# A change to a kernel

A Trainium2 kernel in raw Bass. Each change is traced through the code before it is run; then its result is given, and at the end why.

## The inputs

From the reference program:

~~~python
D_MODEL = 1024
BATCH = 1
SEQ = 256
DEPTH = 2
HEAD_DIM = 64
N_HEADS = 4
BRANCH_WIDTH = N_HEADS * HEAD_DIM
N_BRANCHES = 4
Q_BLOCK = 128
RMS_EPS = 1e-6
DSW_PATTERNS = ((128, 1), (512, 4), (2048, 16))
MLA_Q_RANK = 192
MLA_KV_RANK = 128
MLA_NOPE_DIM = 64
MLA_ROPE_DIM = 32
MLA_V_DIM = 64
ROPE_THETA = 10000.0
NSA_CMP_BLOCK = 32
NSA_CMP_STRIDE = 16
NSA_CMP_HIDDEN = 128
NSA_SEL_BLOCK = 64
NSA_TOP_N = 16
NSA_WINDOW = 512
NSA_KV_DIM = 64
NSA_FORCE_SCORE = 1e9
N_ALIBI_HEADS = 8
D_IN = sum(w for _, w in IN_SPLITS)
N_MIXERS = 2
N_ATTN_LAYERS = (DEPTH + 1) // 2
N_RWKV_LAYERS = DEPTH // 2
DA_HEADS = 8
DA_HEAD_DIM = D_MODEL // (2 * DA_HEADS)
DA_QBLOCK = 128
RMS_EPS_2 = 1e-5
RW_HEAD = 64
RW_HEADS = D_MODEL // RW_HEAD
RW_DECAY_LORA = max(32, int(round(1.8 * D_MODEL ** 0.5 / 32)) * 32)
RW_AAA_LORA = max(32, int(round(1.8 * D_MODEL ** 0.5 / 32)) * 32)
RW_MV_LORA = max(32, int(round(1.3 * D_MODEL ** 0.5 / 32)) * 32)
RW_GN_EPS = 64e-5
MOE_GROUPS = 4
def setup_inputs(seed=0):
    out = dict(first_inputs(seed))
    for name, value in second_inputs(seed + 1).items():
        if name != "x":
            out[name + "_2"] = value
    return out
def setup_inputs(seed=0):
    import zlib
    import numpy as np
    out = dict(_drawn_inputs(seed))
    spreads = {}
    factors = {'mla_q_norm': 7.563,
     'mla_kv_norm': 4.418,
     'nsa_b1': 8.0,
     'nsa_b2': 6.786,
     'b_merge': 8.0,
     'attn_subln_g_2': 6.259,
     'rw_w1_2': 8.0,
     'rw_w2_2': 8.0,
     'rw_a0_2': 5.66,
     'rw_k_k_2': 8.0,
     'rw_k_a_2': 7.034,
     'rw_lnx_g_2': 22.492,
     'rw_lnx_b_2': 24.318,
     'moe_rg_b_2': 8.0,
     'moe_re_b_2': 8.0}
    for name, (base, spread) in spreads.items():
        noise = np.random.default_rng([zlib.crc32(name.encode()), seed]).standard_normal(out[name].shape)
        drawn = base * np.exp(spread * noise) if base else spread * noise
        out[name] = __import__('jax').numpy.asarray(drawn.astype(out[name].dtype))
    for name, factor in factors.items():
        out[name] = (out[name] * factor).astype(out[name].dtype)
    return out
~~~

## The kernel

This version passes the check below. Parts that the changes do not touch are left out, as marked.

~~~python
import math
from contextlib import ExitStack
import numpy as np
import concourse.bass as bass
from concourse import mybir
F = mybir.dt.float32
ALU = mybir.AluOpType
ACT = mybir.ActivationFunctionType
AX = mybir.AxisListType.X
ADD, SUB, MUL, MAX, MIN = ALU.add, ALU.subtract, ALU.mult, ALU.max, ALU.min
P = 128
S = 256
D = 1024
NT = 2
KT = 8
L1 = 2
RING = 4
MORE = 3
# ... lines 19 to 22 left out
ALPHA = 4.0 ** 0.25
# ... lines 24 to 36 left out
        for tt in range(NT):
# ... lines 38 to 40 left out
    per_tile("bc", np.stack([np.where(dist >= 0, -sl_c[h] * dist, NEG) for h in HORD]))
    per_tile("cz", np.stack([causal] * 4))
# ... lines 43 to 47 left out
    for tt in range(NT):
# ... lines 49 to 82 left out
class Queue:
    def __init__(self, name, sem, chained):
        self.name, self.sem, self.chained = name, sem, chained
        self.items, self.n, self.first = [], 0, []
    def add(self, fn, waits=(), inc=1, chain=None):
        waits = list(waits) + self.first
        self.first = []
        if (self.chained if chain is None else chain) and self.n:
            waits.append((self.sem, self.n))
        self.items.append((fn, waits, self.sem if inc else None, 1))
        self.n += 1 if inc else 0
        return (self.sem, self.n)
    def dma(self, out, in_, sem, waits=()):
        self.items.append((lambda e: e.dma_start(out, in_), list(waits) + self.first, sem, 16))
        self.first = []
    def last(self):
        return (self.sem, self.n)
    def ago(self, k):
        return (self.sem, self.n - k)
    def wait_for(self, eng, waits, seen):
        for w in waits:
# ... lines 104 to 107 left out
            if v > seen.get(id(s), 0) and not (s is self.sem and not self.chained):
# ... lines 109 to 122 left out
    def emit(self, eng, items=None, seen=None):
        seen = {} if seen is None else seen
        for fn, waits, sem, by in self.items if items is None else items:
            self.wait_for(eng, waits, seen)
            if by is None:
                flag = eng.value_load(fn, min_val=0, max_val=1)
                a, b = dict(seen), dict(seen)
                with eng.If(flag != 0):
                    self.emit(eng, sem[0], a)
                with eng.Else():
                    self.emit(eng, sem[1], b)
# ... lines 134 to 136 left out
            if sem is not None:
                ins.then_inc(sem, by)
class Chunk:
    def __init__(self, ap, tok):
        self.ap, self.tok, self.free = ap, tok, None
def program(nc, T, out, stop=None, dump=None):
    tabs = tables()
    with ExitStack() as ctx:
        def sb(name, w, parts=P):
            return ctx.enter_context(nc.sbuf_tensor(name, [parts, w], F))[:, :]
        def sem(name):
            return ctx.enter_context(nc.semaphore(name))
        V = Queue("vector", sem("sv"), True)
        A = Queue("scalar", sem("sa"), True)
        G = Queue("gpsimd", sem("sg"), True)
        M = Queue("tensor", sem("sm"), False)
        W = Queue("sync", sem("sw"), False)
        queues = (V, A, G, M, W)
        psum = [ctx.enter_context(nc.psum_tensor(f"ps{i}", [P, 1024], F))[:, :] for i in range(4)]
        pfree = [[] for _ in range(4)]
        pnext = [0]
        def ps():
            i = pnext[0] % 4
            pnext[0] += 1
            return i, psum[i]
        def tt(q, o, a, b, op, *w, **k):
            return q.add(lambda e: e.tensor_tensor(o, a, b, op), w, **k)
        def ts(q, o, a, s1, s2, op0, op1, *w, **k):
            if op1 is None:
                return q.add(lambda e: e.tensor_scalar(o, a, s1, None, op0), w, **k)
            return q.add(lambda e: e.tensor_scalar(o, a, s1, s2, op0, op1), w, **k)
        def stt(o, a, s, b, op0, op1, *w, **k):
            return V.add(lambda e: e.scalar_tensor_tensor(out=o, in0=a, scalar=s, in1=b, op0=op0, op1=op1), w, **k)
        def red(o, a, op, *w, **k):
            return V.add(lambda e: e.tensor_reduce(o, a, AX, op), w, **k)
        def rec(o, a, *w, **k):
            return V.add(lambda e: e.reciprocal(o, a), w, **k)
        def cp(q, o, a, *w, **k):
            if q is A:
                return q.add(lambda e: e.activation(o, a, ACT.Copy), w, **k)
            return q.add(lambda e: e.tensor_copy(o, a), w, **k)
        def act(o, a, f, *w, bias=None, scale=1.0, acc=None, **k):
            kw = {"scale": scale}
            if bias is not None:
                kw["bias"] = bias
            if acc is not None:
                kw["accum_out"] = acc
            return A.add(lambda e: e.activation(o, a, f, **kw), w, **k)
        def ms(q, o, v, *w):
            return q.add(lambda e: e.memset(o, v), w)
        def mm(lst, *w):
            tok = None
            for n, (o, l, r, s0, s1) in enumerate(lst):
                end = n == len(lst) - 1
                tok = M.add(lambda e, o=o, l=l, r=r, s0=s0, s1=s1:
                            e.matmul(o, l, r, start=s0, stop=s1, skip_group_check=True),
                            w if n == 0 else (), inc=1 if end else 0)
            return tok
        def tr(lst, *w):
            tok = None
            for n, (o, i, idt) in enumerate(lst):
                end = n == len(lst) - 1
                tok = M.add(lambda e, o=o, i=i, idt=idt: e.transpose(o, i, idt), w if n == 0 else (),
                            inc=1 if end else 0)
            return tok
        def barrier():
            toks = [q.last() for q in queues if q.n and q is not W]
            for q in (V, A, G, M):
                q.first += [t for t in toks if t[0] is not q.sem]
        def bc(ap, shape):
            return ap.to_broadcast(shape)
        ring = [sb(f"ring{i}", SLOT) for i in range(RING)]
        rsem = [sem(f"sr{i}") for i in range(RING + MORE)]
        rcount = [0] * (RING + MORE)
        rwait = [None] * (RING + MORE)
        order = list(range(RING))
        def lend(aps, waits):
            for m, ap in enumerate(aps):
                ring.append(ap)
                rwait[RING + m] = list(waits)
# ... lines 217 to 220 left out
        def load(*parts):
            k = order.pop(0)
            order.append(k)
            old = rwait[k]
            for j, (dst, src) in enumerate(parts):
# ... lines 226 to 228 left out
                W.dma(dst(ring[k]), src, rsem[k], waits)
                rcount[k] += 16
            rwait[k] = c = Chunk(ring[k], (rsem[k], rcount[k]))
# ... lines 232 to 236 left out
        def load_cols(ap, c0, w):
            c = load((cols(w, ap.shape[0] // P), wsrc(ap, c0, w)))
            c.v = c.ap[:, 0:ap.shape[0] // P * w].rearrange("p (k n) -> p k n", n=w)
            return c
        x = sb("x", 2 * D).rearrange("p (t d) -> p t d", t=NT)
        hb = sb("hb", 2 * D).rearrange("p (t d) -> p t d", t=NT)
        hT = sb("hT", 2 * D).rearrange("p (k s) -> p k s", k=KT)
# ... lines 244 to 247 left out
        def carve(w):
            a = arena[:, apos[0]:apos[0] + w]
            apos[0] += w
            assert apos[0] <= 21900, apos[0]
            return a
        s_c, s_f = sem("s_c"), sem("s_f")
        nload = {id(s_c): 0, id(s_f): 0}
        def start_load(dst, src, s=s_f):
            A.dma(dst, src, s)
            nload[id(s)] += 16
        tab = {}
# ... lines 259 to 269 left out
        rw36 = sb("rw36", 2 * KT * 36).rearrange("p (l k n) -> p l k n", l=2, k=KT)
        lnr = [sb(f"lnr{i}", 2 * D).rearrange("p (a d) -> p a d", a=2) for i in range(1)]
        s_ln = [sem(f"s_ln{i}") for i in range(1)]
        nln = [0]
        lnfree = [None]
        def rows_in(i):
            w = [lnfree[0]] if lnfree[0] else []
            G.dma(lnr[0], T["lrows"][i], s_ln[0], w)
            nln[0] += 16
            return lnr[0], (s_ln[0], nln[0])
        s_x = sem("s_x")
# ... lines 281 to 283 left out
        A.first.append((rsem[1], 16))
# ... lines 285 to 308 left out
        idn = tab["idn"]
# ... lines 310 to 317 left out
        def sml(w):
            if sm_pos[0] + w > 256:
                sm_pos[0] = 0
            o = sm_pos[0]
            sm_pos[0] += w
            return small[:, o:o + w]
        def rms_scale(ss, n, eps, *w):
            t = ts(V, ss, ss, 1.0 / n, eps, MUL, ADD, *w)
            t = act(ss, ss, ACT.Sqrt, t)
            return rec(ss, ss, t)
        def to_T(src, dst, *w, scale=None):
            toks = []
            for half in range(2):
                i, p = ps()
                lst = [(p[:, (k % 4) * 256 + t * P:(k % 4) * 256 + t * P + P],
                        src[:, t, k * P:(k + 1) * P], idn) for k in range(4 * half, 4 * half + 4) for t in range(NT)]
                tok = tr(lst, *w, *pfree[i])
                q = V if half else A
                if scale is None:
                    e = cp(q, dst[:, 4 * half:4 * half + 4, :], p.rearrange("p (k s) -> p k s", k=4), tok)
                else:
                    for k in range(4 * half, 4 * half + 4):
                        pk = p[:, (k % 4) * 256:(k % 4) * 256 + 256]
                        if q is V:
                            e = ts(V, dst[:, k, :], pk, scale(k), None, MUL, None, tok)
                        else:
                            e = act(dst[:, k, :], pk, ACT.Copy, tok, scale=scale(k))
                pfree[i] = [e]
                toks.append(e)
            return toks
# ... lines 348 to 353 left out
        def proj_tok(lhs, rhs, nk, o, c, *w):
            lst = []
            for t in range(NT):
                for k in range(nk):
                    lst.append((o[t], lhs[:, k, t * P:(t + 1) * P], rhs[:, k, c], k == 0, k == nk - 1))
            return mm(lst, *w)
# ... lines 360 to 366 left out
        def scores4(t, score, SL, scale, bias, guard, *w):
            i, p = ps()
            tok = mm(score(p), *w, *pfree[i])
            s_ = Sb[t][:, 0:4 * SL]
            e = stt(s_.rearrange("p (a n) -> p a n", a=2), two(p, 2 * SL), scale,
                    bias.rearrange("p (a n) -> p a n", a=2), MUL, ADD, tok, A.last())
            pfree[i] = [e]
            mx = sml(4)
            red(mx, s_.rearrange("p (u n) -> p u n", u=4), MAX)
            ts(V, mx, mx, -1.0, 1e29 if guard else None, MUL, MIN if guard else None)
            return mx
        def exps4(t, mx, SL, guard):
# ... lines 379 to 381 left out
            for u in range(4):
                act(p4[:, u, :], Sb[t][:, u * SL:(u + 1) * SL], ACT.Exp, e, M.last(), bias=mx[:, u:u + 1],
                    acc=sm[:, u:u + 1])
# ... lines 385 to 389 left out
        def attn4(score, scale, bias, vals, dst, fill, *w):
            got = {}
            for t in (1, 0):
                mx = scores4(t, score(t), P * (t + 1), scale, bias(t), False, *w)
# ... lines 394 to 418 left out
        def dmp(name, ap):
            if dump is not None and name in dump:
                s_ = sem(f"s_d{name}")
# ... lines 422 to 426 left out
        def first_layer(l):
# ... lines 428 to 432 left out
            qT = carve(512).rearrange("p (j s) -> p j s", j=2)
            kT = carve(512).rearrange("p (j s) -> p j s", j=2)
            v = carve(512).rearrange("p (t n) -> p t n", t=NT)
            tmp = carve(1024)
            ss = sml(2)
# ... lines 438 to 461 left out
            def score_qk(q, k, t):
                SL = P * (t + 1)
                def go(p):
                    return [(p[:, hh * 512 + j * SL:hh * 512 + (j + 1) * SL],
                             q[64 * hh:64 * hh + 64, j, t * P:(t + 1) * P],
                             k(hh, j)[:, 0:SL], True, True) for j in range(2) for hh in range(2)]
                return go
            def merge_gate(b, half, dst):
                c = load_cols(T["w_merge"][l, b], 512 * half, 512)
                def step(m):
# ... lines 472 to 476 left out
                    for n in range(2):
                        k = 2 * m + n
                        act(dst[:, k * 256:(k + 1) * 256], p[:, n * 256:(n + 1) * 256], ACT.Sigmoid, tok,
                            bias=vcol("bm", 32 * l + 8 * b + 4 * half + k))
# ... lines 481 to 483 left out
            def fill():
                b, half = gates_left.pop(0)
# ... lines 486 to 517 left out
            rT = carve(256).rearrange("p (k s) -> p k s", k=1)
# ... lines 519 to 523 left out
            ss = sml(4)
# ... lines 525 to 595 left out
            def score_b(t):
                SL = P * (t + 1)
                tk = slice(t * P, (t + 1) * P)
                def go(p):
                    lst = []
                    for j in range(2):
                        for hh in range(2):
                            o = p[:, hh * 512 + j * SL:hh * 512 + (j + 1) * SL]
                            lst.append((o, qT[64 * hh:64 * hh + 64, j, tk], kT[64 * hh:64 * hh + 64, j, 0:SL], True, False))
                            lst.append((o, rT[:, 0, tk], krm[:, 2 * j + hh, 0:SL], False, True))
                    return lst
# ... lines 607 to 689 left out
            got = {}
            for t in (1, 0):
# ... lines 692 to 695 left out
                mx = scores4(t, score_c, 32, 0.125, tab[f"cm{t}"], True, qe, kve)
# ... lines 697 to 764 left out
            i2, p2 = ps()
            tok = mm(lst, V.last(), *pfree[i])
            tok2 = mm([(p2[:, 0:512], tab["upp"], sp[1], True, True)], *pfree[i2])
# ... lines 768 to 788 left out
            for b in range(4):
                cb = load_cols(T["w_branch"][l, b], 0, D)
                for half in range(2):
                    i2, p2 = ps()
                    tok2 = proj_T(cb.v, yT[b], 2, [(p2[:, n * 256:(n + 1) * 256], slice((4 * half + n) * P, (4 * half + n + 1) * P))
                                                   for n in range(4)], cb.tok, A.last(), *pfree[i2])
                    cb.free = M.last()
                    if b < 3:
                        sg = sgates[b][:, 1024 * half:1024 * half + 1024]
                    else:
                        sg = sg3[half]
                    e = tt(V, sg, sg, p2, MUL, tok2)
                    pfree[i2] = [e]
                    m3 = sgates[0][:, 1024 * half:1024 * half + 1024]
                    if b:
                        lnfree[0] = tt(V, m3, m3, sg, ADD)
                if b == 0:
                    sg3 = [tmp, Pb[1]]
                    for half in range(2):
                        step = merge_gate(3, half, sg3[half])
# ... lines 809 to 811 left out
            for half in range(2):
                c = load_cols(T["w_out"][l], 512 * half, 512)
                i, p = ps()
                o = p.rearrange("p (t n) -> p t n", t=NT)
                tok = proj_tok(mT, c.v, KT, [o[:, t, :] for t in range(NT)], slice(0, 512), c.tok, V.last(), *pfree[i])
                c.free = M.last()
                xs = x[:, :, 512 * half:512 * half + 512]
# ... lines 819 to 821 left out
            first_layer(l)
            if stop == f"l{l}":
                break
        def final_norm():
            r, rt = rows_in(0)
            ss = sml(2)
            for t in range(NT):
                act(hb[:, t, :], x[:, t, :], ACT.Square, acc=ss[:, t:t + 1])
# ... lines 830 to 853 stand in the diff
            kT = carve(2048).rearrange("p (h s) -> p h s", h=8)
            v = carve(2048).rearrange("p (t n) -> p t n", t=NT)
            o = carve(2048).rearrange("p (t n) -> p t n", t=NT)
            oT = carve(2048).rearrange("p (k s) -> p k s", k=KT)
            for buf in (Sb, Pb, PTb):
                buf[:] = [carve(512), carve(1024)]
            tmp = carve(256)
            wq = T["attn_w_qkv_2"][0]
            xe = to_T(x, hT, V.last())
            lam = sml(4)
            for n in range(2):
                tt(V, tmp[:, 0:64], rrow("lam", 64, 128 * n), rrow("lam", 64, 128 * n + 64), MUL)
                red(lam[:, n:n + 1], tmp[:, 0:64], ADD)
            act(lam[:, 0:2], lam[:, 0:2], ACT.Exp, V.last())
            tt(V, lam[:, 2:3], lam[:, 1:2], lam[:, 0:1], SUB, A.last())
            lneg = carve(1)
# ... lines 870 to 894 stand in the diff
                    return [(p[:, cc * 512 + hl * SL:cc * 512 + (hl + 1) * SL],
                             qT[64 * cc:64 * cc + 64, 2 * g + hl, t * P:(t + 1) * P],
                             kT[64 * cc:64 * cc + 64, 2 * g + hl, 0:SL], True, True)
                            for hl in range(2) for cc in range(2)]
# ... lines 899 to 905 stand in the diff
                sums4(ri, tok, False)
                ts(V, ri[:, 2:4], ri[:, 2:4], lneg, None, MUL, None)
                s4 = Sb[t][:, 0:4 * SL].rearrange("p (u n) -> p u n", u=4)
                tt(V, s4, p4, bc(ri.unsqueeze(2), [P, 4, SL]), MUL)
                a = Sb[t][:, 0:2 * SL]
                e = tt(V, a, a, Sb[t][:, 2 * SL:4 * SL], ADD)
                i, p = ps()
                tok = tr([(p[:, n * P:(n + 1) * P], a[:, n * P:(n + 1) * P], idn) for n in range(2 * (t + 1))],
                         e, *pfree[i])
                pt = PTb[t][:, 0:2 * SL]
                e = cp(A, pt, p[:, 0:2 * SL], tok)
                pfree[i] = [e]
                i, p = ps()
                lst = []
                for hl in range(2):
                    for s in range(t + 1):
                        n = hl * (t + 1) + s
                        h = 2 * g + hl
                        lst.append((p[:, hl * P:(hl + 1) * P], pt[:, n * P:(n + 1) * P], v[:, s, h * P:(h + 1) * P], s == 0, s == t))
                tok = mm(lst, e, *pfree[i])
# ... lines 926 to 962 stand in the diff
            gl, el = lo[:, :, 0:4], lo[:, :, 4:36]
            ex = carve(64).rearrange("p (t n) -> p t n", t=NT)
            eq = carve(64).rearrange("p (t n) -> p t n", t=NT)
            k1 = carve(64).rearrange("p (t n) -> p t n", t=NT)
            mx, gp, ix, m1, m2 = (carve(2) for _ in range(5))
            def col(a, n):
                return bc(a.unsqueeze(2), [P, 2, n])
            def first_of(dst, val, n, iota, m):
                tt(V, eq[:, :, 0:n], val, col(m, n), ALU.is_ge)
                ts(V, eq[:, :, 0:n], eq[:, :, 0:n], -1000.0, 1000.0, MUL, ADD)
                tt(V, eq[:, :, 0:n], eq[:, :, 0:n], bc(iota.unsqueeze(1), [P, 2, n]), ADD)
                red(ix, eq[:, :, 0:n], MIN)
                tt(V, dst, bc(iota.unsqueeze(1), [P, 2, n]), col(ix, n), ALU.is_equal)
            red(mx, gl, MAX)
            g4 = ex[:, :, 0:4]
            tt(V, g4, gl, col(mx, 4), SUB)
            act(g4, g4, ACT.Exp, V.last())
            red(gp, g4, ADD, A.last())
            rec(gp, gp)
            oh = carve(8).rearrange("p (t n) -> p t n", t=NT)
            first_of(oh, gl, 4, tab["iog"], mx)
            ts(V, oh, oh, -2 * NEG, NEG, MUL, ADD)
            oh8 = bc(oh.rearrange("p t g -> p (t g)").unsqueeze(2), [P, 8, 8])
# ... lines 986 to 990 left out
            red(m1, em, MAX)
            o1 = k1
            first_of(o1, em, 32, tab["ioe"], m1)
            e2 = carve(64).rearrange("p (t n) -> p t n", t=NT)
            stt(e2.rearrange("p t n -> p (t n)"), o1.rearrange("p t n -> p (t n)"), 2 * NEG, em.rearrange("p t n -> p (t n)"), MUL, ADD)
            red(m2, e2, MAX)
            o2 = ex
            first_of(o2, e2, 32, tab["ioe"], m2)
            tt(V, m2, m2, m1, SUB)
            act(m2, m2, ACT.Exp, V.last())
            ts(V, m1, m2, 1.0, None, ADD, None, A.last())
            rec(m1, m1)
# ... lines 1003 to 1008 left out
        def moe(l, lni):
            apos[0] = 0
            acc = mT.rearrange("p k s -> p (k s)").rearrange("p (t d) -> p t d", t=NT)
# ... lines 1012 to 1016 left out
            xe = [carve(1024) for _ in range(2)]
            ogT = [carve(256) for _ in range(2)]
            oh, og = carve(256), carve(256)
            scratch = apos[0]
            gu = [carve(512), carve(512)]
            hs_ = [carve(256).rearrange("p (k n) -> p k n", k=4) for _ in range(2)]
            sg = [carve(256).rearrange("p (k n) -> p k n", k=4) for _ in range(2)]
            yb = carve(1024)
            end = apos[0]
            apos[0] = scratch
            hid = [carve(1024), carve(1024)]
            dsg = carve(1024)
# ... lines 1029 to 1037 stand in the diff
                      (p[:, 32:64], tab["one"], sel[:, 0, :], False, True),
                      (p[:, 64:96], tab["one"], sel[:, 0, :], True, False),
                      (p[:, 64:96], tab["one"], sel[:, 1, :], False, True)], V.last(), *pfree[i])
            ts(V, pos, sel, -1000.0, 1000.0, MUL, ADD)
            tt(V, pos, pos, p[:, 0:64].rearrange("p (t n) -> p t n", t=NT), ADD, tok)
            cnt = sml(16)
            red(cnt, p[:, 64:96].rearrange("p (q a) -> p q a", a=2), MAX)
            pfree[i] = [V.last()]
            ts(V, cnt, cnt, CAP + 0.5, None, ALU.is_gt, None)
# ... lines 1047 to 1050 left out
            def places(pr, *w):
                pr = min(pr, E // 2 - 1)
                e2 = slice(2 * pr, 2 * pr + 2)
                tt(V, oh4, bc(pos[:, :, e2].unsqueeze(3), [P, 2, 2, CAP]),
                   bc(tab["ios"].unsqueeze(1).unsqueeze(1), [P, 2, 2, CAP]), ALU.is_equal, *w)
                tt(V, og4, oh4, bc(gates[:, :, e2].unsqueeze(3), [P, 2, 2, CAP]), MUL)
            def gather(pr, buf, buf2, *w):
# ... lines 1058 to 1060 left out
                tok2 = tr([(buf2[:, t * P:(t + 1) * P], og[:, t * P:(t + 1) * P], idn) for t in range(NT)])
                d = xe[pr % 2]
                cp(A, d[:, 0:512], buf[:, 0:512], tok)
                cp(V, d[:, 512:1024], buf[:, 512:1024], tok)
                cp(A, ogT[pr % 2], buf2[:, 0:256], tok2)
                places(pr + 1, tok2)
            places(0)
            gather(0, psum[0], psum[1], V.last())
            for pr in range(E // 2):
# ... lines 1070 to 1081 left out
                for a in range(2):
                    c0, c1 = gu_c[a]
# ... lines 1084 to 1106 left out
                for a in range(2):
                    c0, c1 = gu_c[a]
                    o = pg[:, 512 * a:512 * a + 512]
                    lst = [(o[64 * m:64 * m + 64, :], xp[:, k, a * CAP:(a + 1) * CAP], c.v[:, k, :], k == 0, k == KT - 1)
                           for k in range(KT) for m, c in enumerate((c0, c1))]
                    tok = mm(lst, c0.tok, c1.tok, v_in, a_all)
# ... lines 1113 to 1116 left out
                for a in range(2):
                    o = psum[0][:, 512 * a:512 * a + 512]
                    tok = tr([(o[:, k * P:(k + 1) * P], gu[a][:, k * P:(k + 1) * P], idn) for k in range(4)], a_gu, v_all)
# ... lines 1120 to 1124 left out
                for n in range(2):
                    h = slice(n * 512, (n + 1) * 512)
# ... lines 1127 to 1129 left out
                for n in range(2):
                    h = slice(n * 512, (n + 1) * 512)
                    tok = mm([(psum[n][:, 512 * t:512 * t + 512], ogT[pr % 2][:, t * P:(t + 1) * P], yb[:, h], True, True)
                              for t in range(NT)], A.ago(1 - n))
                    for t in range(NT):
                        tt(V, acc[:, t, h], acc[:, t, h], psum[n][:, 512 * t:512 * t + 512], ADD, tok)
                for q in (V, A, M):
                    q.join()
                for a in range(2):
                    for c in gu_c[a]:
                        c.free = (M.sem, m0 + 1 + a)
                    dn_c[a].free = M.last()
            give_back()
# ... lines 1143 to 1149 stand in the diff
            def big():
                return carve(2048).rearrange("p (k s) -> p k s", k=KT)
            def flat(a):
                return a.rearrange("p k s -> p (k s)")
            rT, kT, kk, aT, Lc = (big() for _ in range(5))
            vt = carve(2048).rearrange("p (t n) -> p t n", t=NT)
            gt = carve(2048).rearrange("p (t n) -> p t n", t=NT)
            bon = carve(32).rearrange("p (t h) -> p t h", t=NT)
            pc = carve(32).rearrange("p (k c) -> p k c", k=KT)
            st = carve(512).rearrange("p (k n) -> p k n", k=KT)
            mark = apos[0]
            xx, xa_, lw = (big() for _ in range(3))
            xb_, xc_ = mT, hb.rearrange("p t d -> p (t d)").rearrange("p (k s) -> p k s", k=KT)
            loT, om = carve(256), carve(8)
            xe = to_T(x, hT, V.last())
            ts(V, xx[:, :, 0:1], hT[:, :, 0:1], -1.0, None, MUL, None, *xe)
            tt(V, xx[:, :, 1:S], hT[:, :, 0:S - 1], hT[:, :, 1:S], SUB)
            def mix(i, dst, *w):
                for k in range(KT):
                    tok = stt(dst[:, k, :], xx[:, k, :], vcol("mu", 8 * i + k), hT[:, k, :], MUL, ADD, *w)
                return tok
            def proj(n, xw, src, d):
                for half in range(2):
                    c = load_cols(T["rw_w_rkv_2"][0, n], 512 * half, 512)
                    i, p = ps()
                    tok = proj_T(c.v, src, KT, [(p[:, m * 256:(m + 1) * 256], slice(m * P, (m + 1) * P)) for m in range(4)],
                                 c.tok, xw, *pfree[i])
                    c.free = tok
                    pfree[i] = [cp(A, d[:, 4 * half:4 * half + 4, :], p.rearrange("p (k s) -> p k s", k=4), tok)]
                return tok
            xk, xw, xa = mix(1, xa_), mix(3, xb_), mix(4, xc_)
            tk_ = proj(1, xk, xa_, kT)
            c = load((cols(288), T["lora1"].rearrange("(k p) n -> p k n", p=P)))
# ... lines 1183 to 1188 left out
            ta = mm([(p[64:128, 512:768], lv[:, k, 64:128], xc_[:, k, :], k == 0, k == 7) for k in range(KT)], xa)
# ... lines 1190 to 1195 left out
            for base, dst, bias in ((0, lw, "w0"), (64, aT, "a0")):
                for half in range(2):
# ... lines 1198 to 1200 left out
                    for n in range(4):
                        t_ = act(dst[:, 4 * half + n, :], p[:, n * 256:(n + 1) * 256], ACT.Sigmoid, tok,
                                 bias=vcol(bias, 4 * half + n))
# ... lines 1204 to 1243 left out
            for half in range(2):
                c = load_cols(T["rw_w_rkv_2"][0, 2], 512 * half, 512)
                i, p = ps()
                o3 = p.rearrange("p (t n) -> p t n", t=NT)
# ... lines 1248 to 1250 left out
            spare_k = [order.pop(0) for _ in range(3)]
            spare = [ring[k] for k in spare_k]
            for k in spare_k[0:2]:
                zero = ms(G, ring[k], 0.0, lambda old=rwait[k]: old.free)
# ... lines 1255 to 1292 left out
            B = []
# ... lines 1294 to 1321 left out
            for t in range(NT):
                d, pl = B[t], place[t]
                ta = spread(A, bd[pl["a"]], aa, t, free[pl["a"]])
                tb = spread(A, bd[pl["b"]], bT, t, free[pl["b"]])
# ... lines 1326 to 1331 left out
            for t in range(NT):
# ... lines 1333 to 1335 left out
                for src, dst, one, m, big_, f in ((d["N"], d["n"], d["Y"], "m16", d["nb"], fr[0]),
                                                  (d["D"], d["d"], d["X"], "n16", d["db"], fr[1])):
                    tok = tt(V, u3(dst), u3(src), mask(m), MUL)
                    for c in range(2):
                        tok2 = cp(A, half_of(big_, c), rows_of(dst, c), tok, f)
# ... lines 1341 to 1350 left out
            for step in range(4):
                for t in range(NT):
                    d = B[t]
                    w = [d["bd"], d["st"]]
                    for g in range(2):
                        us = slice(8 * g, 8 * g + 8)
                        got = [prod(d["db"], d["P"], g, *w), prod(d["nb"], d["Q"], g)]
# ... lines 1358 to 1370 left out
            for mn, md in (("m32", "n32"), (None, "n64")):
# ... lines 1372 to 1394 left out
                for t in range(NT):
                    d = B[t]
                    got = []
                    for g in range(2):
                        us = slice(8 * g, 8 * g + 8)
                        got = [("Y",) + prod(d["db"], d["P"], g, d["b"], d["c"])]
                        if mn:
                            got.append(("X",) + prod(d["nb"], d["Q"], g))
                        for inv, i, p, tok in got:
                            pfree[i] = [tt(V, u3(d[inv])[:, us], u3(d[inv])[:, us], p[:, 0], ADD, tok)]
                    d["st"], d["bd"] = V.last(), M.last()
            for t in range(NT):
                d = B[t]
                d["mv"], d["U"], d["btok"], d["ktok"] = d["n"], d["X"], d["d"], bd[t][:, 0:1024]
                for src, dst in ((bT, d["btok"]), (kT, d["ktok"])):
                    i, p = ps()
                    tok = tr([(p[:, k * P:(k + 1) * P], src[:, k, t * P:(t + 1) * P], idn) for k in range(KT)],
                             V.last(), A.last(), *pfree[i])
                    pfree[i] = [cp(A, dst, p, tok)]
            def blk_(a, c, u):
                return a[64 * c:64 * c + 64, u * 64:(u + 1) * 64]
            for t in range(NT):
                d = B[t]
                i, p = ps()
# ... lines 1419 to 1426 stand in the diff
                for c in range(2):
                    rows = slice(64 * c, 64 * c + 64)
# ... lines 1429 to 1445 stand in the diff
                        k, hh = u // 2, u % 2
# ... lines 1447 to 1491 stand in the diff
            dmp("x1", x)
            if stop != "fn":
                diff_attention()
                dmp("xa", x)
                if stop != "da":
                    if stop != "rw":
                        moe(0, 2)
                        dmp("xm0", x)
# ... lines 1500 to 1505 left out
        A.items.append((lambda e: None, [(s_o, 16)], None, 0))
        for d in dumps:
            A.items.append((lambda e: None, [d], None, 0))
        block = ctx.enter_context(nc.Block())
        @block.sync
        def _(eng):
            W.emit(eng)
        @block.gpsimd
        def _(eng):
            G.emit(eng)
        @block.scalar
        def _(eng):
            A.emit(eng)
        @block.tensor
        def _(eng):
            M.emit(eng)
        @block.vector
        def _(eng):
# ... lines 1524 to 1526 left out
_ROWS = (("subln", 128), ("lam", 256), ("mb", 72), ("nb2v", 128))
# ... lines 1528 to 1539 left out
def layout(i):
# ... lines 1541 to 1556 left out
    rows = np.tile(np.concatenate([r[n] for n, _ in _ROWS])[None], (P, 1))
# ... lines 1558 to 1576 left out
def kernel(**inputs):
# ... lines 1578 to 1581 left out
    T = {k: nc.dram_tensor(f"in_{k}", a.shape, mybir.dt.from_np(a.dtype), kind="ExternalInput").ap() for k, a in arrays.items()}
# ... lines 1583 to 1586 left out
~~~

## The check

Each version is built for the chip and then run in the instruction-level simulator with its race detector on. The run must end, and the outputs must be finite and agree with the reference within bounds. A version can fail by a data race, a semaphore race, a deadlock, NaN or inf, wrong values, a read of memory that it has not written, or a refusal by the build. The simulator fills memory that was never written with NaN and refuses most reads of bytes that still belong to an earlier tile.

## Change 1, to the kernel above

~~~diff
--- before.py
+++ after.py
@@ -830,24 +830,31 @@
             rms_scale(ss, D, 1e-6, A.last())
             for t in range(NT):
                 lnfree[0] = stt(x[:, t, :], x[:, t, :], ss[:, t:t + 1], r[:, 0, :], MUL, MUL, rt)
-        def layer_norm(src, i, *w):
-            r, rt = rows_in(i)
-            ss = sml(4)
-            for t in range(NT):
-                stt(x[:, t, :], x[:, t, :], ALPHA, src(t), MUL, ADD, *w)
-            for t in range(NT):
-                red(ss[:, t:t + 1], x[:, t, :], ADD)
-            ts(V, ss[:, 0:2], ss[:, 0:2], 1.0 / D, None, MUL, None)
-            for t in range(NT):
-                ts(V, x[:, t, :], x[:, t, :], ss[:, t:t + 1], None, SUB, None)
-            for t in range(NT):
-                act(hb[:, t, :], x[:, t, :], ACT.Square, V.last(), acc=ss[:, 2 + t:3 + t])
-            rms_scale(ss[:, 2:4], D, 1e-5, A.last())
-            for t in range(NT):
-                stt(x[:, t, :], x[:, t, :], ss[:, 2 + t:3 + t], r[:, 0, :], MUL, MUL, rt)
-            for t in range(NT):
-                lnfree[0] = tt(V, x[:, t, :], x[:, t, :], r[:, 1, :], ADD)
+        def layer_norm(src, rows, *w, tiles=(0, 1)):
+            r, rt = rows
+            ss = sml(2 * NT).rearrange("p (a t) -> p a t", a=2)
+            ta, tb = [(V.sem, 0)] * NT, [(V.sem, 0)] * NT
+            for t in tiles:
+                e = stt(x[:, t, :], x[:, t, :], ALPHA, src(t), MUL, ADD, *w)
+                ta[t] = act(hb[:, t, :], x[:, t, :], ACT.Copy, e, acc=ss[:, 0, t:t + 1])
+            for t in tiles:
+                e = ts(V, ss[:, 0, t:t + 1], ss[:, 0, t:t + 1], -1.0 / D, None, MUL, None, ta[t])
+                tb[t] = act(hb[:, t, :], x[:, t, :], ACT.Square, e, bias=ss[:, 0, t:t + 1], acc=ss[:, 1, t:t + 1])
+            for t in tiles:
+                e = ts(V, ss[:, 1, t:t + 1], ss[:, 1, t:t + 1], 1.0 / D, 1e-5, MUL, ADD, tb[t])
+                ta[t] = act(ss[:, 1, t:t + 1], ss[:, 1, t:t + 1], ACT.Sqrt, e)
+            for t in tiles:
+                rec(ss[:, 1, t:t + 1], ss[:, 1, t:t + 1], ta[t])
+                stt(x[:, t, :], x[:, t, :], ss[:, 0, t:t + 1], r[:, 0, :], ADD, MUL, rt)
+                lnfree[0] = stt(x[:, t, :], x[:, t, :], ss[:, 1, t:t + 1], r[:, 1, :], MUL, ADD)
             return V.last()
+        def tile_T(t, src, dst, *w):
+            i, p = ps()
+            tok = tr([(p[:, k * P:(k + 1) * P], src[:, t, k * P:(k + 1) * P], idn) for k in range(KT)], *w, *pfree[i])
+            d = dst[:, :, t * P:(t + 1) * P]
+            pfree[i] = [cp(q, d[:, 4 * h:4 * h + 4], p[:, 512 * h:512 * h + 512].rearrange("p (k s) -> p k s", k=4), tok)
+                        for h, q in enumerate((A, V))]
+            return pfree[i]
         def diff_attention():
             apos[0] = 0
             qT = carve(2048).rearrange("p (h s) -> p h s", h=8)
@@ -870,25 +877,22 @@
             ts(V, lneg, lam[:, 2:3], 0.2, None, SUB, None)
             sub = carve(128)
             ts(V, sub, rrow("subln", 128), 0.8, None, MUL, None)
-            toks = []
-            for n, d in enumerate((qT, qT, kT, kT)):
-                c = load_cols(wq, 512 * n, 512)
+            ready = [[], []]
+            def proj_qk(d, c0, half):
+                c = load_cols(wq, c0 + 512 * half, 512)
                 i, p = ps()
                 tok = proj_T(c.v, hT, KT, [(p[:, m * 256:(m + 1) * 256], slice(m * P, (m + 1) * P)) for m in range(4)],
                              c.tok, *xe, *pfree[i])
                 c.free = M.last()
-                e = cp(A, d[:, 4 * (n % 2):4 * (n % 2) + 4, :], p.rearrange("p (h s) -> p h s", h=4), tok)
-                pfree[i] = [e]
-            toks.append(e)
-            for n in range(2):
-                c = load_cols(wq, 2048 + 512 * n, 512)
+                pfree[i] = [cp(A, d[:, 4 * half:4 * half + 4, :], p.rearrange("p (h s) -> p h s", h=4), tok)]
+                ready[half] += pfree[i]
+            def proj_v(half):
+                c = load_cols(wq, 2048 + 512 * half, 512)
                 i, p = ps()
                 o3 = p.rearrange("p (t n) -> p t n", t=NT)
                 tok = proj_tok(hT, c.v, KT, [o3[:, t, :] for t in range(NT)], slice(0, 512), c.tok, *pfree[i])
                 c.free = M.last()
-                e = cp(V, v[:, :, 512 * n:512 * n + 512], o3, tok)
-                pfree[i] = [e]
-            toks.append(e)
+                pfree[i] = [cp(A, v[:, :, 512 * half:512 * half + 512], o3, tok)]
             def score(g, t):
                 SL = P * (t + 1)
                 def go(p):
@@ -899,7 +903,7 @@
                 return go
             def front(g, t):
                 SL = P * (t + 1)
-                mx = scores4(t, score(g, t), SL, 0.125, tab[f"cz{t}"], False, *toks)
+                mx = scores4(t, score(g, t), SL, 0.125, tab[f"cz{t}"], False, *ready[g // 2])
                 return exps4(t, mx, SL, False)
             def back(g, t, p4, ri, tok):
                 SL = P * (t + 1)
@@ -926,37 +930,51 @@
                 pfree[i] = [cp(A, o[:, t, 2 * g * P:(2 * g + 2) * P], p[:, 0:256], tok)]
             units = [(g, t) for g in range(4) for t in (1, 0)]
             got = {}
+            among = {0: lambda: proj_v(0), 1: lambda: proj_qk(qT, 0, 1), 2: lambda: proj_qk(kT, 1024, 1), 3: lambda: proj_v(1)}
+            proj_qk(qT, 0, 0)
+            proj_qk(kT, 1024, 0)
             for n, un in enumerate(units):
                 got[un] = front(*un)
+                if n in among:
+                    among[n]()
                 if n:
                     back(*units[n - 1], *got[units[n - 1]])
-            back(*units[-1], *got[units[-1]])
-            o8 = o.rearrange("p t (h n) -> p (t h) n", h=8)
-            h8 = hb.rearrange("p t (h n) -> p (t h) n", h=8)
-            ss = sml(16)
-            tt(V, h8, o8, o8, MUL, A.last())
-            red(ss, h8, ADD)
-            rms_scale(ss, 128, 1e-5)
-            tt(V, o8, o8, bc(ss.unsqueeze(2), [P, 16, 128]), MUL)
-            tt(V, o8, o8, bc(sub.unsqueeze(1), [P, 16, 128]), MUL)
-            e = to_T(o, oT, V.last())
-            out_proj(T["attn_w_o_2"][0], oT, 1, *e)
-        def out_proj(w, srcT, lni, *wt):
-            i0, p0 = ps()
-            i1, p1 = ps()
-            pp = (p0, p1)
-            for half in range(2):
-                c = load_cols(w, 512 * half, 512)
-                tok = proj_tok(srcT, c.v, KT, [pp[t][:, 512 * half:512 * half + 512] for t in range(NT)], slice(0, 512),
-                               c.tok, *wt, *pfree[i0], *pfree[i1])
+            def head_norm(t):
+                o8 = o[:, t, :].rearrange("p (h n) -> p h n", h=8)
+                h8 = hb[:, t, :].rearrange("p (h n) -> p h n", h=8)
+                ss = sml(8)
+                tt(V, h8, o8, o8, MUL, A.last())
+                red(ss, h8, ADD)
+                rms_scale(ss, 128, 1e-5)
+                tt(V, o8, o8, bc(ss.unsqueeze(2), [P, 8, 128]), MUL)
+                return tt(V, o8, o8, bc(sub.unsqueeze(1), [P, 8, 128]), MUL)
+            def part(t):
+                def go():
+                    if t == 0:
+                        back(*units[-1], *got[units[-1]])
+                    return tile_T(t, o, oT, head_norm(t))
+                return go
+            out_proj(T["attn_w_o_2"][0], oT, 1, [(t, part(t)) for t in (1, 0)])
+        def out_proj(w, srcT, lni, parts):
+            cs = [load_cols(w, 512 * half, 512) for half in range(2)]
+            got = []
+            for t, ready in parts:
+                wt = ready()
+                i, p = ps()
+                tok = mm([(p[:, 512 * half:512 * half + 512], srcT[:, k, t * P:(t + 1) * P], cs[half].v[:, k, :], k == 0, k == KT - 1)
+                          for half in range(2) for k in range(KT)], cs[0].tok, cs[1].tok, *wt, *pfree[i])
+                got.append((t, i, p, tok))
+            for c in cs:
                 c.free = M.last()
-            e = layer_norm(lambda t: pp[t], lni, tok)
-            pfree[i0] = pfree[i1] = [e]
+            rows = rows_in(lni)
+            for t, i, p, tok in got:
+                e = layer_norm(lambda t: p, rows, tok, tiles=(t,))
+                pfree[i] = [e]
+                tile_T(t, x, hT, e)
             barrier()
         def route(l, gates, sel):
-            xe = to_T(x, hT, V.last())
-            i, p = ps()
-            tok = proj_tok(hT, rw36[:, l], KT, [p[:, t * 512:t * 512 + 36] for t in range(NT)], slice(0, 36), *xe, *pfree[i])
+            i, p = ps()
+            tok = proj_tok(hT, rw36[:, l], KT, [p[:, t * 512:t * 512 + 36] for t in range(NT)], slice(0, 36), *pfree[i])
             lo = carve(72).rearrange("p (t n) -> p t n", t=NT)
             e = tt(V, lo, two(p, 36), bc(rrow("mb", 36, 36 * l).unsqueeze(1), [P, 2, 36]), ADD, tok)
             pfree[i] = [e]
@@ -1029,9 +1047,9 @@
             apos[0] = end
             lend([carve(SLOT) for _ in range(MORE)], [q.last() for q in (V, A, G, M)])
             apos[0] = scratch
+            ms(G, acc, 0.0)
             route(l, gates, sel)
             dmp(f"g{l}", gates)
-            ms(V, acc, 0.0)
             i, p = ps()
             tok = mm([(p[:, 0:32], tab["st1"], sel[:, 0, :], True, True),
                       (p[:, 32:64], tab["st1"], sel[:, 1, :], True, False),
@@ -1143,7 +1161,7 @@
             for k in range(4):
                 pfree[k] = [V.last(), A.last()]
             dmp(f"moe{l}", acc)
-            layer_norm(lambda t: acc[:, t, :], lni)
+            layer_norm(lambda t: acc[:, t, :], rows_in(lni))
             barrier()
         def rwkv():
             apos[0] = 0
@@ -1419,8 +1437,32 @@
                 tok = mm([(blk_(p, c, u), blk_(d["ak"], c, u), blk_(vt[:, t, :], c, u), True, True)
                           for u in range(16) for c in range(2)], V.last(), *pfree[i])
                 pfree[i] = [cp(V, d["mv"], p, tok)]
+            lnfree[0] = V.last()
             barrier()
             s3 = stb.rearrange("p (k a n) -> p k a n", k=KT, a=2)
+            r, rtok = rows_in(4)
+            def norm_ops(t):
+                y = hb[:, t, :]
+                h16 = y.rearrange("p (h n) -> p h n", h=16)
+                sq = B[0]["ak"]
+                s16 = sq.rearrange("p (h n) -> p h n", h=16)
+                mu, va = carve(16), carve(16)
+                def wide(a):
+                    return bc(a.unsqueeze(2), [P, 16, 64])
+                def last():
+                    lnfree[0] = tt(V, y, y, r[:, 1, :], ADD)
+                return [lambda: red(mu, h16, ADD, M.last()), lambda: ts(V, mu, mu, 1.0 / 64, None, MUL, None),
+                        lambda: tt(V, h16, h16, wide(mu), SUB), lambda: tt(V, sq, y, y, MUL), lambda: red(va, s16, ADD),
+                        lambda: rms_scale(va, 64, 64e-5), lambda: tt(V, h16, h16, wide(va), MUL),
+                        lambda: tt(V, y, y, r[:, 0, :], MUL, rtok), last,
+                        lambda: tt(V, s16, vt[:, t, :].rearrange("p (h n) -> p h n", h=16), wide(bon[:, t, :]), MUL),
+                        lambda: tt(V, y, y, sq, ADD), lambda: tt(V, y, y, gt[:, t, :], MUL)]
+            norms = [norm_ops(t) for t in range(NT)]
+            def some(t, n):
+                for _ in range(n if t else 0):
+                    if norms[0]:
+                        norms[0].pop(0)()
+            v_s = a_s = None
             for t in range(NT):
                 d, v_, y = B[t], vt[:, t, :], hb[:, t, :]
                 mv, U = d["mv"], d["U"]
@@ -1429,17 +1471,21 @@
                     tk = slice(t * P + 64 * c, t * P + 64 * c + 64)
                     i, p = ps()
                     tok = mm([(p[rows, k * P:(k + 1) * P], aa[:, k, tk], stb[:, k * P:(k + 1) * P], True, True)
-                              for k in range(KT)], V.last(), A.last(), *pfree[i])
+                              for k in range(KT)], v_s, a_s, *pfree[i])
                     i2, p2 = ps()
                     tok2 = mm([(p2[rows, k * P:(k + 1) * P], rT[:, k, tk], stb[:, k * P:(k + 1) * P], True, True)
                                for k in range(KT)], *pfree[i2])
                     pfree[i] = [tt(V, mv[rows], mv[rows], p[rows], ADD, tok)]
                     v_mv = V.last()
                     pfree[i2] = [cp(A, y[rows], p2[rows], tok2)]
+                    a_y = A.last()
+                    some(t, 1)
                     i, p = ps()
                     tok = mm([(blk_(p, c, u), blk_(d["Y"], c, u), blk_(mv, c, u), True, True) for u in range(16)],
                              v_mv, *pfree[i])
                     pfree[i] = [cp(V, U[rows], p[rows], tok)]
+                    v_u = V.last()
+                    some(t, 3)
                     i2, p2 = ps()
                     lst2 = []
                     for u in range(16):
@@ -1447,45 +1493,33 @@
                         o = p2[64 * hh:64 * hh + 64, k * 64:(k + 1) * 64]
                         lst2.append((o, blk_(d["btok"], c, u), blk_(U, c, u), True, False))
                         lst2.append((o, blk_(d["ktok"], c, u), blk_(v_, c, u), False, True))
-                    tok2 = mm(lst2, V.last(), *pfree[i2])
+                    tok2 = mm(lst2, v_u, *pfree[i2])
                     s2 = st.rearrange("p k n -> p (k n)")
                     tt(V, s2, s2, p2[:, 0:512], ADD, tok2)
                     pfree[i2] = [V.last()]
                     e = tt(V, st, st, bc(pc[:, :, 2 * t + c:2 * t + c + 1], [P, 8, 64]), MUL)
                     cp(A, s3[64:128, :, 1], st[64:128], e)
-                    cp(V, s3[0:64, :, 0], st[0:64])
+                    v_s = cp(V, s3[0:64, :, 0], st[0:64])
+                    a_s = A.last()
+                    some(t, 2)
                     i, p = ps()
                     lst = []
                     for u in range(16):
                         lst.append((blk_(p, c, u), blk_(d["rb"], c, u), blk_(U, c, u), True, False))
                         lst.append((blk_(p, c, u), blk_(d["rk"], c, u), blk_(v_, c, u), False, True))
                     tok = mm(lst, *pfree[i])
-                    pfree[i] = [tt(V, y[rows], y[rows], p[rows], ADD, tok, A.last())]
+                    pfree[i] = [tt(V, y[rows], y[rows], p[rows], ADD, tok, a_y)]
             for k in spare_k:
                 rwait[k] = [V.last(), A.last(), M.last()]
                 order.append(k)
-            lnfree[0] = V.last()
             dmp("wkv", hb)
-            r, rtok = rows_in(4)
-            h16 = hb.rearrange("p t (h n) -> p (t h) n", h=16)
-            sq = flat(rT).rearrange("p (u n) -> p u n", u=32)
-            mu, va = carve(32), carve(32)
-            red(mu, h16, ADD, M.last())
-            ts(V, mu, mu, 1.0 / 64, None, MUL, None)
-            tt(V, h16, h16, bc(mu.unsqueeze(2), [P, 32, 64]), SUB)
-            tt(V, sq, h16, h16, MUL)
-            red(va, sq, ADD)
-            rms_scale(va, 64, 64e-5)
-            tt(V, h16, h16, bc(va.unsqueeze(2), [P, 32, 64]), MUL)
-            tt(V, hb, hb, bc(r[:, 0:1, :], [P, 2, D]), MUL, rtok)
-            lnfree[0] = tt(V, hb, hb, bc(r[:, 1:2, :], [P, 2, D]), ADD)
-            tt(V, sq, vt.rearrange("p t (h n) -> p (t h) n", h=16),
-               bc(bon.rearrange("p t h -> p (t h)").unsqueeze(2), [P, 32, 64]), MUL)
-            tt(V, h16, h16, sq, ADD)
-            tt(V, hb, hb, gt, MUL)
-            oT = kT
-            e = to_T(hb, oT, V.last())
-            out_proj(T["rw_w_o_2"][0], oT, 3, *e)
+            def part(t):
+                def go():
+                    for f in norms[t]:
+                        f()
+                    return tile_T(t, hb, kT, V.last())
+                return go
+            out_proj(T["rw_w_o_2"][0], kT, 3, [(t, part(t)) for t in range(NT)])
         s_o = sem("s_o")
         if stop is None or stop[0] != "l":
             final_norm()
~~~

### Trace

1. Hunks in order.
 - `layer_norm` takes `rows` and `tiles`, and its row sums move to ScalarE accumulators. `tile_T` is new: one PSUM tile, copied out by A and V.
 - The q/k/v projections become `proj_qk` and `proj_v`, interleaved with the units. `front` waits on `ready[g // 2]`.
 - `head_norm(t)`, `part(t)` and `out_proj(..., parts)` work per token tile. Each tile gets its own `ps()` result, held in `got`. `route` drops its transpose and reads hT.
 - In `moe`, the zeroing of acc (mT) moves from V to G, ahead of `route`. The final norm calls `rows_in(lni)`.
 - In `rwkv`, `rows_in(4)` moves before the state loop. `norm_ops` uses `B[0]["ak"]` as scratch, the waits become `v_s, a_s, v_u, a_y`, and the tail becomes parts.

2. `layer_norm` arithmetic. Accumulator 0 is sum(x), which `-1.0 / D` turns into -mu. Square with that bias sums (x-mu)^2. After `1.0 / D, 1e-5`, Sqrt and reciprocal, the two `stt` lines give (x-mu)*g, then *rstd+b. This matches the removed code. For t = 1 alone, `ta` and `tb` are indexed only at 1, so each wait is that tile's ACT token. The hb write by Copy waits on `e` from V, which itself waited on the projection matmul, and that follows the transposes that read hb. The values are right if `src(t)` is right.

3. Are q/k ready for each unit? Units 0 to 3 are g = 0 and 1 and use `ready[0]`, filled by `proj_qk(qT, 0, 0)` and `proj_qk(kT, 1024, 0)`. After n = 1 and n = 2 the half-1 calls fill `ready[1]`, and g = 2 begins at n = 4. Columns 0 and 1024 plus 512*half match the old 512*n. For v, head pairs g = 0 and 1 need columns 0 to 511, written by `proj_v(0)` at n = 0, before `back(units[0])` at n = 1. Pairs g = 2 and 3 need half 1, written at n = 3, and the first such back is at n = 5. The copy is now on A. In `back`, the value matmul waits for `e`, a later A copy, and A is chained, so it covers v.

4. PSUM rotation in the new `out_proj` for attention. `ps()` hands out `pnext[0] % 4`, so a tile comes back after four calls, and only `pfree[i]` protects it. The parts are `[(t, part(t)) for t in (1, 0)]`. Let the next index be a.
 - Trip t = 1: `part(1)` skips `back`. `head_norm(1)` calls `sml` but not `ps`. `tile_T(1, o, oT, ...)` takes a and sets `pfree[a]`. Then `i, p = ps()` in `out_proj` takes a+1. The matmuls write both 512-column halves of psum[a+1], and `got.append((t, i, p, tok))` keeps it. No line sets `pfree[a+1]` here.
 - Trip t = 0: `part(0)` first runs `back(*units[-1], ...)`. Its first `i, p = ps()`, for the probability transposes, takes a+2. Its second, for the value matmuls, takes a+3. `tile_T(0, ...)` takes a+4, which is a. Then `out_proj`'s `ps()` takes a+5, which is a+1.
 So both entries of `got` name the same PSUM tile.

5. Does some wait still hold the second projection back? Its waits are `cs[0].tok, cs[1].tok, *wt, *pfree[i]`. `pfree[a+1]` is the token left by that tile's user before `out_proj`, older than the t = 1 projection. `wt` is the pair of `tile_T(0)` copies on A and V. The reader of the t = 1 result is `stt(x[:, t, :], x[:, t, :], ALPHA, src(t), ...)`, issued on V only after the loop over `parts` ends. V is chained, so that read follows V's `tile_T(0)` copy, but it waits only on the first projection's `tok`. The second projection also needs only those copies. The V read of psum[a+1] and TensorE's writes to it are therefore unordered.

6. Could hidden code shift the count? The body of `sums4` is left out. Zero further calls give the collision above. One further call would make `tile_T(0)` itself land on a+1, still before the `stt`, again with a stale `pfree`. No extra call protects the held tile, since nothing recorded its reader before reuse. On values: psum[a+1] holds token tile 1's projection, and matmuls with `k == 0` start flags replace it by token tile 0's. A late V read would give x[:, 1] the wrong projection. The Trainium skill's PSUM page also says that a TensorE write and a VectorE read on one bank and quadrant at once is a collision, with semaphores required by bank. Here the bank is even the same bytes.

7. The same rotation in `rwkv`: `part(t)` there has no `back`. The calls are tile_T a, projection a+1, tile_T a+2, projection a+3, all distinct. The following `tile_T(t, x, hT, e)` takes a, whose `pfree` is set, then a+1, whose `pfree[i] = [e]` was just set by the first norm. That instance is sound.

8. State loop tokens. `v_s` and `a_s` cover the two halves of stb. `v_u` covers U, and `a_y` covers the A copy of y. V overwrites the even half of stb after waiting on the later `tok2`, and matmuls complete in program order on TensorE. On the first trip both tokens are None. The lines of `wait_for` that would skip None are left out, so that stays undecided. The op counts are 1+3+2 per c, twice, making 12, equal to the 12 lambdas of tile 0. Where `B[0]["ak"]` and lnr live among the scratch buffers is in left-out lines.

9. `ms(G, acc, 0.0)`: the later V add `tt(V, acc[:, t, h], acc[:, t, h], ..., ADD, tok)` waits only on M. The previous barrier tokens predate the memset, `lend` took `G.last()` before it, and the joins printed name V, A and M, not G. No printed wait orders V after that memset. A hidden barrier in the left-out lines could, so this is a second, weaker suspicion of the same class. It comes later in the run.

10. `route` without the transpose: both `tile_T(t, x, hT, e)` calls precede `barrier()`, so the first M item after it waits on A and V. hT is complete by then.

11. Weighing: the earliest fault is in the attention `out_proj`. Its second projection is written into the PSUM tile that still holds tile 1's result, unordered with the V `stt` that reads it. It follows from printed lines and does not depend on schedule. Wrong values would follow too, but a race detector meets the unordered pair first. The G memset of acc is a possible later race. The forecast is a data race.

Verdict before the run: it fails with a data race (chance of passing: 4 in 100).

### Result

The version failed with a data race.

~~~text
PsumBankConflict: PSUM bank conflict (core 0): PE WRITE(ps1) and the earlier DVE READ(ps1) both use PSUM bank 2, partitions 0-31, and nothing orders them: the earlier instruction is DVE instruction #391 and engine PE is only synchronized with DVE instructions through #390.
Prior Instruction I-18091 : DVE TensorScalarPtr wait:S[sv]>=390 out=[dt.float32@x_set+1024:[[2048, 128], [1, 1024]]] in=[dt.float32@x_set+1024:[[2048, 128], [1, 1024]], 1.4142135623730951, dt.float32@ps1_set:[[1024, 128], [1, 1024]]] op0=AluOpType.mult reverse0=False op1=AluOpType.add reverse1=False apply_transpose=False is_tensor_scalar_addr=False is_scalar_tensor_tensor=True is_tensor_tensor_scan=False negate_second_output=False  update:S[sv]++1
Current Instruction I-6051 :  PE Matmult wait:S[sv]>=390 out=[dt.float32@ps1_set:[[1024, 128], [1, 512]]] in=[dt.float32@ring0_set:[[4096, 128], [1, 512]], dt.float32@arena_set+8192:[[21900, 128], [1, 128]]] start_tensor_calc=True stop_tensor_calc=False tile_size=(128, 128) tile_position=(0, 0) 
~~~

## Trying a fix

Steps 4 and 5 found this fault: `ps1` is psum[a+1], DVE instruction #391 is tile 1's `stt`, and the PE Matmult, synchronized only through #390, starts tile 0's projection. `out_proj` must skip held tiles. Step 9's unordered memset of acc also needs a V wait.

~~~diff
--- before.py
+++ after.py
@@ -962,4 +962,6 @@
                 wt = ready()
                 i, p = ps()
+                while i in [g[1] for g in got]:
+                    i, p = ps()
                 tok = mm([(p[:, 512 * half:512 * half + 512], srcT[:, k, t * P:(t + 1) * P], cs[half].v[:, k, :], k == 0, k == KT - 1)
                           for half in range(2) for k in range(KT)], cs[0].tok, cs[1].tok, *wt, *pfree[i])
@@ -1057,5 +1059,5 @@
                       (p[:, 64:96], tab["one"], sel[:, 0, :], True, False),
                       (p[:, 64:96], tab["one"], sel[:, 1, :], False, True)], V.last(), *pfree[i])
-            ts(V, pos, sel, -1000.0, 1000.0, MUL, ADD)
+            ts(V, pos, sel, -1000.0, 1000.0, MUL, ADD, G.last())
             tt(V, pos, pos, p[:, 0:64].rearrange("p (t n) -> p t n", t=NT), ADD, tok)
             cnt = sml(16)
~~~

Tile 0's projection now takes a+2, whose `pfree` names the copy in the last `back`. The later `tile_T` calls take a+3 and a, both recorded. In `rwkv` nothing is skipped. The wait on `G.last()` puts the memset before every V add to acc, and G's memset needs only the earlier barrier, so no cycle arises. The remaining risk is a fault later in the run, such as scratch sharing in left-out lines of `rwkv`. Chance of passing: 77 in 100.

The patched version passed the check.

The run confirms the cure for the reused PSUM tile; the patched version was not run on a chip. The try's count takes left-out `sums4` to draw no tile, which the message bears out: both projections drew `ps1`. "also needs a V wait" guesses too: it may be more order than needed. `while` guards only the projection's choice; `back` and `tile_T` inside `ready()` could still draw a held tile if the number of calls changed.

## Why change 1 failed

Deciding rule: a write to a PSUM bank and quadrant must be ordered after another engine's last read there, by a direct wait or through a chain of waits. The code shows that order missing, and the check enforces it by bank. Before the change, `out_proj` took both tiles together, and no `ps()` call came before `layer_norm` had read them. A chip would be harmed too: besides the collision, a late read could take tile 0's projection for tile 1.

The trace in hindsight. The forecast was right, by the real cause. Steps 4 and 5 decided it: three calls stand between the two projections, so the second returns to a+1, and the message has a = 0. Step 6 left `sums4` open; the message naming the projection rather than `tile_T(0)` agrees with no extra call.

Step 2 is false as a general claim where it says that `e` "itself waited on the projection matmul, and that follows the transposes that read hb". Attention's transposes read `o`, hb being V scratch there, and the `moe` call has no projection; V's chaining orders the attention case. Step 11's "Wrong values would follow too" is stronger than the code shows: step 6 makes it depend on a late read, and in the message the read is the earlier access.

Step 9's doubt about `ms(G, acc, 0.0)` was not decided: the first run stopped earlier and the patched version adds a wait, while left-out lines may already order it. Step 8's None tokens remain in the patched version and passed.

To carry over. When a change defers the reader of a rotating PSUM tile to a later loop, count every allocation before that reader, including those inside callbacks, and check that the tile's free token names the reader before the index comes round again.
